# A change to a kernel

A Trainium2 kernel in raw Bass. Each change is traced through the code before it is run; then its result is given, and at the end why.

## The inputs

From the reference program:

~~~python
D_MODEL = 1024
BATCH = 1
SEQ = 512
DEPTH = 2
HEAD_DIM = 64
N_HEADS = D_MODEL // HEAD_DIM
A_KV_HEADS = 4
CMP_BLOCK = 32
CMP_STRIDE = 16
CMP_HIDDEN = 256
SEL_BLOCK = 64
N_SELECT = 16
WINDOW_A = 512
QUERY_BLOCK = 128
B_KV_HEADS = 2
WINDOW_B = 128
N_A_LAYERS = max(1, DEPTH // 2)
D_FF = 2816
CONV_WIDTH = 3
ROPE_THETA = 10000.0
EPS = 1e-6
NEG = -1e30
FORCE = 1e6
A_SPLIT = [N_HEADS * HEAD_DIM] + [A_KV_HEADS * HEAD_DIM] * 6 + [3 * N_HEADS]
A_IN_COLS = sum(A_SPLIT)
N_EVEN = (DEPTH + 1) // 2
N_ODD = DEPTH // 2
BLOCK = 128
A_HEADS = 8
A_KV_HEADS_2 = 2
A_GROUP = A_HEADS // A_KV_HEADS_2
A_HEAD_DIM = D_MODEL // 16
A_WINDOW = 128
A_WIDTH = A_HEADS * A_HEAD_DIM
A_KV_WIDTH = A_KV_HEADS_2 * A_HEAD_DIM
B_WIDTH = D_MODEL // 2
POOL_WINDOWS = (2, 4, 8, 16)
B_GROUPS = len(POOL_WINDOWS)
B_GROUP_DIM = B_WIDTH // B_GROUPS
EVEN_IN = A_WIDTH + 2 * A_KV_WIDTH + B_WIDTH
C_HEADS = 8
C_NOPE = 64
C_ROPE = 32
C_VDIM = 64
C_Q_RANK = D_MODEL // 4
D_BLOCKS = 8
def setup_inputs(seed=0):
    out = dict(first_inputs(seed))
    for name, value in second_inputs(seed + 1).items():
        if name != "x":
            out[name + "_2"] = value
    return out
def setup_inputs(seed=0):
    import zlib
    import numpy as np
    out = dict(_drawn_inputs(seed))
    spreads = {}
    factors = {'norm_attn': 5.98,
     'kv_norm': 8.0,
     'b_sinks': 13.401,
     'e_norm_mix_2': 4.47,
     'e_sink_2': 8.0,
     'e_pool_scale_2': 4.854,
     'o_norm_mix_2': 10.96,
     'o_g_cq_2': 42.315,
     'o_g_ckv_2': 47.186,
     'o_conv_b_2': 23.68,
     'o_lru_ba_2': 200.0,
     'o_lru_bx_2': 64.0,
     'final_norm_2': 23.195,
     'norm_mlp_2': 7.159}
    for name, (base, spread) in spreads.items():
        noise = np.random.default_rng([zlib.crc32(name.encode()), seed]).standard_normal(out[name].shape)
        drawn = base * np.exp(spread * noise) if base else spread * noise
        out[name] = jnp.asarray(drawn.astype(out[name].dtype))
    for name, factor in factors.items():
        out[name] = (out[name] * factor).astype(out[name].dtype)
    return out
~~~

## The kernel

This version passes the check below. Parts that the changes do not touch are left out, as marked.

~~~python
from contextlib import ExitStack
import numpy as np
import concourse.bass as bass
from concourse import mybir
F32 = mybir.dt.float32
F32R = mybir.dt.float32r
BF16 = mybir.dt.bfloat16
ALU = mybir.AluOpType
ACT = mybir.ActivationFunctionType
AX_X = mybir.AxisListType.X
P = 128
SEQ = 512
QT = SEQ // P
DM = 1024
KD = DM // P
HD = 64
# ... lines 17 to 19 left out
UNIT = 16 * P
# ... lines 21 to 28 left out
MLA_QK = MLA_NOPE + MLA_ROPE
LRU_TILES = 4
LRU_C = 8.0
# ... lines 32 to 84 left out
VEC, VEC_N = vector_columns()
# ... lines 86 to 102 left out
def build_program(nc, d, layers=LAYERS):
    first, n_units = unit_plan(layers)
    L_END = len(layers)
    with ExitStack() as ctx:
# ... lines 107 to 121 left out
        w_raw = [sb(f"w_raw{s}", [P, UNIT]) for s in range(2)]
        w_hi = [sb(f"w_hi{s}", [P, UNIT], F32R) for s in range(2)]
        w_lo = [sb(f"w_lo{s}", [P, UNIT], F32R) for s in range(2)]
        vec = sb("vec", [P, VEC_N])
        cos, sin = sb("cos", [P, SEQ]), sb("sin", [P, SEQ])
        rstd_b = sb("rstd_b", [P, SEQ])
        rstd_t = sb("rstd_t", [P, QT])
        rms_t = sb("rms_t", [P, QT])
        ident = sb("ident", [P, P])
        ident_b = sb("ident_b", [P, P], BF16)
        perm = sb("perm", [P, P])
# ... lines 133 to 138 left out
        ssum = sb("ssum", [P, SEQ])
# ... lines 140 to 143 left out
        lru_c = sb("lru_c", [P, 2, 8])
# ... lines 145 to 153 left out
        lru_work = [gates[:, k // 4, 8 * (k % 4):8 * (k % 4) + 8] for k in range(8)]
# ... lines 155 to 160 left out
        second = overlay(
# ... lines 162 to 171 left out
            size=0, before=half_mid,
        )
        mids = overlay(
            [("mid", [P, 2 * CHUNK, 2, SEQ], F32R)],
            [("cmp_x", [P, 2, 2, NSA_GROUPS, HALF_TOK], F32R)],
            size=2 * half_mid,
# ... lines 178 to 185 left out
        temps = overlay(
# ... lines 187 to 189 left out
             ("silu_a", [P, 2, SEQ], F32), ("ffn_y", [P, 2, SEQ], F32)],
            [("relu_z", [P, 2, 2, SEQ], F32), ("mlp_u", [P, 2, 2, SEQ], F32)],
            [("cmp_f", [P, 2, NSA_GROUPS, HALF_TOK], F32), ("kt", [P, 2, 2, SEQ], F32),
# ... lines 193 to 198 stand in the diff
            size=24 * 1024 + 32,
        )
        prob, prob_t, rope_t, zq = (temps[x] for x in ("prob", "prob_t", "rope_t", "zq"))
# ... lines 202 to 207 stand in the diff
        D = ctx.enter_context(nc.psum_tensor("D", [P, 4, SEQ], F32))
# ... lines 209 to 214 stand in the diff
        w_loaded = [sem("w_loaded0"), sem("w_loaded1")]
        w_high = sem("w_high")
        w_low = sem("w_low")
        w_used = sem("w_used")
        d_free = [sem("d_free0"), sem("d_free1")]
        xg_high = sem("xg_high")
# ... lines 221 to 226 stand in the diff
        ms_done = sem("ms_done")
        rms_done = sem("rms_done")
        rstd_done = sem("rstd_done")
        rstd_x = sem("rstd_x")
        rstd_in = sem("rstd_in")
# ... lines 232 to 273 left out
        lru_abs = sem("lru_abs")
        lru_exp = sem("lru_exp")
# ... lines 276 to 298 left out
        mla_out = sem("mla_out")
        mla_rot = sem("mla_rot")
# ... lines 301 to 307 stand in the diff
        pairs_before = totals(layers, {k: a * b for k, (a, b) in PAIRS.items()})
        rounds_before = totals(layers, {"nsa": 4})
        tiles_before = totals(layers, {"nsa": 8, "swa": 8, "even": 4, "odd": 4})
        qtiles_before = totals(layers, {"nsa": 8, "swa": 8, "even": 4})
        krope_before = totals(layers, {"nsa": 2, "swa": 1, "even": 1})
        v_before = totals(layers, {"swa": 1, "even": 1})
        staged_before = totals(layers, {k: n * PAIRS[k][1] for k, n in STAGES.items()})
        tables_before = totals(layers, {k: 1 for k in ROTARY})
        NAMES = {"nsa": ["norm_attn0"], "swa": ["norm_attn1"], "even": ["e_norm"], "odd": ["o_norm"],
                 "between": ["final1"],
# ... lines 318 to 323 stand in the diff
            return xg[:, k, 0, :], xg[:, k, 1, :]
        def x_kv(k):
# ... lines 326 to 357 left out
        def pair_of(kind, n, i=0):
# ... lines 359 to 362 left out
            if kind == "even":
                return window_pair(n, 3, {0: M_GE, 2: M_LE}, NSA_HEADS, i)
# ... lines 365 to 380 stand in the diff
                    sp.wait_ge(w_low, 2 * i + s - 1)
                    sp.dma_start(w_raw[s][:], d["weights"][2 * i + s]).then_inc(w_loaded[s], 16)
            if total % 2:
                sp.wait_ge(w_low, total - 2)
                sp.dma_start(w_raw[0][:], d["weights"][total - 1]).then_inc(w_loaded[0], 16)
            for t in range(KD // 2):
                sp.wait_ge(out_ready, t + 1)
                sp.dma_start(d["out"][:, 2 * t:2 * t + 2, :], h[:, 2 * t:2 * t + 2, :]).then_inc(out_done, 16)
# ... lines 389 to 395 stand in the diff
                return last
            def unit_arrives(u, i=0):
# ... lines 398 to 402 left out
            def project(u, x, outs=2, ks=KD, i=0, norm=None):
                unit_arrives(u, i)
                s = u % 2
                for o in range(outs):
                    for k in range(ks):
                        if norm is not None and o == 0 and k % 2 == 0:
                            pe.wait_ge(xg_low, 4 * splits_before[norm] + k // 2 + 1)
# ... lines 410 to 416 stand in the diff
                last.then_inc(ms_done, 1)
                pe.wait_ge(rstd_done, norm + 1)
                for t in range(QT):
                    last = nc.tensor.matmul(X[:, 2, span(t)], rstd_t[:, t:t + 1].to_broadcast([P, P]),
                                            ident[:, :], start=True, stop=True)
                last.then_inc(rstd_x, 1)
            def between(l, at):
                norm_sums(l)
            def feed_forward(l, kind, at):
                for name, count in PHASES[kind]:
                    u0 = at[name]
                    if name in INNER[kind]:
                        done = 0
                        if name == "in0":
                            project(u0, x_norm, norm=l)
                            norm_sums(l)
                            project(u0 + 1, x_norm)
                            done = 2
                        with pe.Fori(0, (count - done) // 2) as i:
                            for j in range(2):
                                project(u0 + done + j, x_norm, i=i)
                    else:
                        ks, slot, units = OUTER[kind][name]
                        pe.wait_ge(mid_low, inner_before[l] + units)
                        with pe.Fori(0, 2) as i:
                            for j in range(2):
                                project(u0 + j, x_mid(slot), ks=ks, i=i)
            def scores(kind, n, a, i):
# ... lines 445 to 448 left out
                for o, f in enumerate(halves):
                    last = nc.tensor.matmul(X[:, 2 * par + o, 0:cols], f["q"], f["keys"], start=True,
                                            stop=not f["masks"], skip_group_check=bool(f["masks"]) or f["sink"] is not None)
                for o, f in enumerate(halves):
                    for b, m in f["masks"]:
                        last = nc.tensor.matmul(X[:, 2 * par + o, span(b)], ident_b[:, :], m, start=False, stop=True,
                                                skip_group_check=True)
                if halves[0]["sink"] is not None:
                    for o, f in enumerate(halves):
                        last = nc.tensor.matmul(X[:, 2 * par + o, cols:cols + 1], ones_row[:, :], f["sink"],
# ... lines 459 to 519 left out
            def query_round(kind, l, u0, i):
                for j in range(2):
                    project(u0 + j, x_norm, outs=1, i=i)
                for j in range(2):
                    pe.wait_ge(d_free[(u0 + j) % 2], (u0 + j) // 2 + 1 + i)
                    nc.tensor.matmul(X[:, j, :], perm[:, :], zq[:, j, :], start=True, stop=True).then_inc(q_rot, 1)
# ... lines 526 to 535 left out
            def key_value(l, u, x, norm):
                unit_arrives(u)
                s = u % 2
                for k in range(KD):
                    if k % 2 == 0:
                        pe.wait_ge(xg_low, 4 * splits_before[norm] + k // 2 + 1)
# ... lines 542 to 548 left out
            def key_swap(l, u):
                pe.wait_ge(d_free[u % 2], u // 2 + 1)
                nc.tensor.matmul(X[:, 0, :], perm[:, :], kz2[:, :], start=True, stop=True).then_inc(k_rot, 1)
            def nsa(l, at):
# ... lines 553 to 616 left out
                nc.tensor.matmul(X[:, 0, 0:P], perm[:, :], kcz[:, :], start=True, stop=True).then_inc(cmp_rot, 1)
# ... lines 618 to 646 left out
            def odd(l, at):
# ... lines 648 to 666 left out
                for n, tiles in enumerate(((0, 1), (2,))):
                    pe.wait_ge(lat_sqd, n + 1)
                    for t in range(QT):
                        for k in tiles:
                            last = nc.tensor.matmul(X[:, 3, 4 * n + t:4 * n + t + 1], lat_sq[:, k, span(t)],
# ... lines 672 to 674 left out
                    for t in range(QT):
                        last = nc.tensor.matmul(X[:, n, span(t)], lat_r[:, 4 * n + t:4 * n + t + 1].to_broadcast([P, P]),
                                                ident[:, :], start=True, stop=True)
                    last.then_inc(lat_x, 1)
                nc.tensor.matmul(X[64:96, 2, :], perm_m[64:96, :], kr_z[64:96, :],
# ... lines 680 to 704 left out
                for n in range(4):
                    pe.wait_ge(mla_ready, max(1, n))
                    for j in range(2):
                        last = nc.tensor.matmul(X[64:96, 2 * (n % 2) + j, :], perm_m[64:96, :],
# ... lines 709 to 717 left out
            programs = {"between": between, "nsa": nsa, "swa": swa, "even": even, "odd": odd}
            for l, kind in enumerate(layers):
                if kind in INNER:
                    feed_forward(l, kind, first[l])
                else:
                    programs[kind](l, first[l])
# ... lines 724 to 730 stand in the diff
            def split_high(u, i=0):
                act.wait_ge(w_loaded[u % 2], 16 * (u // 2 + 1 + i))
                if not isinstance(i, int) or u >= 2:
                    act.wait_ge(w_used, u - 1 + 2 * i)
                copy(w_hi[u % 2][:], w_raw[u % 2][:]).then_inc(w_high, 1)
            def used(u, i=0):
                act.wait_ge(w_used, u + 1 + 2 * i)
            def gain_high(l, t):
                if layers[l] == "swa":
                    for j in range(2):
                        copy(mid[:, CHUNK + 2 * t + j, 0, :], h[:, 2 * t + j, :],
                             scale=vec[:, bass.ds(VEC["kv_norm"] + 2 * t + j, 1)])
                for j in range(2):
                    ins = copy(xg[:, 2 * t + j, 0, :], h[:, 2 * t + j, :],
                               scale=vec[:, bass.ds(GAIN[l] + 2 * t + j, 1)])
# ... lines 746 to 754 stand in the diff
                for name, tile in zip(names, (cos, sin)):
# ... lines 756 to 773 stand in the diff
                act.wait_ge(d_free[u % 2], u // 2 + 1 + i)
                for o in range(2):
                    c = tile + o * FFN_TILES + 2 * i
                    ins = nc.scalar.activation(conv_out[:, par, o, :], conv_in[:, par, o, 2:], ACT.Identity,
                                               scale=vec[:, bass.ds(w + c, 1)], bias=vec[:, bass.ds(b + c, 1)])
# ... lines 779 to 783 left out
            def mlp_unit(u, m, slot, i=0):
# ... lines 785 to 788 left out
                nc.scalar.activation(mlp_u[:, par], relu_z[:, par], ACT.Square).then_inc(act_step, 1)
                act.wait_ge(act_step, steps.tick())
                copy(mid[:, bass.ds(slot + 4 * i, 2), 0, :], mlp_u[:, par]).then_inc(mid_high, 1)
            def feed_forward(l, kind, at):
                for name, count in PHASES[kind]:
                    u0 = at[name]
                    if name in INNER[kind]:
                        slot, before = INNER[kind][name]
                        def unit(k, i=0):
                            if kind == "ffn":
                                if not isinstance(i, int) or k + 2 <= count:
                                    split_high(u0 + k + 2, i)
                                ffn_unit(l, u0 + k, conv_before[l] + before + k, slot + k, before + k, i)
                            else:
                                split_high(u0 + k + 1, i)
                                mlp_unit(u0 + k, inner_before[l] + before + k, slot + 2 * k, i)
                        done, tail = 0, 0
                        if kind == "ffn":
                            tail = 2
                            if name != "in0":
                                split_high(u0 + 1)
                        if name == "in0":
                            split_high(u0 + 1)
# ... lines 812 to 814 left out
                            else:
                                mlp_unit(u0, inner_before[l], slot)
# ... lines 817 to 819 left out
                        with act.Fori(0, times) as i:
# ... lines 821 to 861 left out
            def query_round(kind, l, u0, i):
                for j in range(2):
                    split_high(u0 + j + 1, i)
                    used(u0 + j, i)
                    copy(zq[:, j, :], D[:, 2 * ((u0 + j) % 2), :]).then_inc(d_free[(u0 + j) % 2], 1)
                if kind == "nsa":
                    r = rounds_before[l] + i + 1
                    act.wait_ge(c_shifted, r)
                    nc.scalar.activation(c_prob, c_shift, ACT.Exp).then_inc(c_exped, 1)
# ... lines 871 to 873 left out
            def values_out(l, u, bank):
                for t in range(QT):
                    ins = copy(va2[:, t, :, :], D[:, bank, span(t)].rearrange("p (g e) -> p g e", g=2),
                               scale=rstd_t[:, t:t + 1])
# ... lines 878 to 885 left out
            def nsa(l, at):
                load_tables(l)
                u = at["cmp_in"]
                copy(pos_x[:, 0, :], vec[:, VEC["cmp_pos"]:VEC["cmp_pos"] + 64]).then_inc(cmp_high, 1)
# ... lines 890 to 904 left out
                for t in range(QT):
                    s = (u + t // 2) % 2
                    ins = copy(vall[:, t], D[:, 2 * s + t % 2, :].rearrange("p (b g e) -> p b g e", b=2, g=4),
                               scale=rstd_t[:, t:t + 1])
# ... lines 909 to 914 left out
                for t in range(QT):
                    ins = nc.scalar.activation(gates[:, t, :], D[:, 2 * (u % 2), t * 64:t * 64 + 48], ACT.Sigmoid,
                                               scale=rstd_t[:, t:t + 1])
# ... lines 918 to 929 left out
                copy(kcz[:, :], X[:, 2, 0:P]).then_inc(cmp_z, 1)
                act.wait_ge(cmp_out, 2)
                copy(vc_all[:, :, :], X[:, 3, 0:4 * HD].rearrange("p (g e) -> p g e", g=4)).then_inc(cmp_z, 1)
# ... lines 933 to 957 left out
            def odd(l, at):
                load_tables(l, ("cos_m", "sin_m"))
                u = at["xr"]
                for n in range(2):
# ... lines 962 to 965 left out
                    for j in range(2):
                        t = 2 * n + j
                        ins = nc.scalar.activation(lru_x[:, t, :], xr_in[:, j, 2:2 + SEQ], ACT.Identity,
                                                   scale=vec[:, VEC["conv_w"] + 8 + t:VEC["conv_w"] + 9 + t],
# ... lines 970 to 980 left out
                for batch in range(2):
# ... lines 982 to 999 left out
                    for m in range(4):
# ... lines 1001 to 1005 left out
                        nc.scalar.activation(lru_w[:, 2 * m, :], lru_ri[:, m, 0, :], ACT.Exp, scale=lru_c[:, 0, c:c + 1])
                        nc.scalar.activation(lru_w[:, 2 * m + 1, :], lru_ri[:, m, 0, :], ACT.Tanh,
                                             scale=lru_c[:, 1, c:c + 1]).then_inc(lru_decay, 1)
# ... lines 1009 to 1015 left out
                split_high(at["cq"] + 1)
                act.wait_ge(d_free[at["cq"] % 2], at["cq"] // 2 + 1)
                nc.scalar.activation(lat_sq[:, 0:2, :], lat[:, 0:2, :], ACT.Square).then_inc(lat_sqd, 1)
                split_high(at["ckv"] + 1)
                act.wait_ge(d_free[at["ckv"] % 2], at["ckv"] // 2 + 1)
                nc.scalar.activation(lat_sq[:, 2, :], lat[:, 2, :], ACT.Square).then_inc(lat_sqd, 1)
                for n in range(2):
                    act.wait_ge(lat_ms, n + 1)
                    rms(lat_r[:, 4 * n:4 * n + 4], X[:, 3, 4 * n:4 * n + 4], P * (2 - n)).then_inc(lat_rms, 1)
# ... lines 1025 to 1029 left out
                split_high(u + 1)
                for head in range(MLA_HEADS):
# ... lines 1032 to 1035 left out
                    ins = copy(mla_q[0:MLA_QK, head, :], D[0:MLA_QK, 2 * (u % 2) + head % 2, :],
                               scale=float(MLA_QK) ** -0.5)
                    ins.then_inc(mla_z if head < 7 else d_free[u % 2], 1)
                u = at["ukv"]
                split_high(u + 1)
# ... lines 1041 to 1053 left out
                for head in range(MLA_HEADS):
                    ins = copy(mla_k[64:96, head, :], kr_z[64:96, :])
                ins.then_inc(kr_in, 1)
# ... lines 1057 to 1076 stand in the diff
                dve.wait_ge(dve_step, steps.tick())
            def f(ap):
                return ap.bitcast(F32)
            def low(out, x, high):
                return nc.vector.tensor_tensor(out, x, f(high), ALU.subtract)
            def split_low(u, i=0):
                dve.wait_ge(w_high, u + 1 + 2 * i)
                low(w_lo[u % 2][:], w_raw[u % 2][:], w_hi[u % 2][:]).then_inc(w_low, 1)
            def used(u, i=0):
                dve.wait_ge(w_used, u + 1 + 2 * i)
            def by_rstd(shape):
                return rstd_b[:, :].unsqueeze(1).to_broadcast(shape)
            def gain_low(l, t):
                dve.wait_ge(xg_high, 4 * splits_before[l] + 1 + t)
                if layers[l] == "swa":
                    for j in range(2):
                        nc.vector.scalar_tensor_tensor(
                            mid[:, CHUNK + 2 * t + j, 1, :], h[:, 2 * t + j, :],
                            vec[:, bass.ds(VEC["kv_norm"] + 2 * t + j, 1)],
                            f(mid[:, CHUNK + 2 * t + j, 0, :]), ALU.mult, ALU.subtract)
                for j in range(2):
                    ins = nc.vector.scalar_tensor_tensor(
                        xg[:, 2 * t + j, 1, :], h[:, 2 * t + j, :], vec[:, bass.ds(GAIN[l] + 2 * t + j, 1)],
                        f(xg[:, 2 * t + j, 0, :]), ALU.mult, ALU.subtract)
                ins.then_inc(xg_low, 1)
            def rstd(norm):
                dve.wait_ge(rms_done, norm + 1)
                nc.vector.reciprocal(rstd_t[:, :], rms_t[:, :]).then_inc(rstd_done, 1)
            def residual(u, t, i=0):
                used(u, i)
# ... lines 1107 to 1134 stand in the diff
                nc.vector.tensor_tensor(conv_in[:, par, :, 2:], D[:, 2 * s:2 * s + 2, :],
                                        by_rstd([P, 2, SEQ]), ALU.mult).then_inc(d_free[s], 1)
                if ahead:
                    split_low(u + 2, i)
                dve.wait_ge(conv_tap, n + 1 + 2 * i)
                for tap in (1, 0):
                    for o in range(2):
                        c = VEC[f"ffn_w{nth[l]}"] + 44 * tap + tile + o * FFN_TILES + 2 * i
                        out = conv_out[:, par, o, :]
                        ins = nc.vector.scalar_tensor_tensor(out, conv_in[:, par, o, tap:tap + SEQ],
                                                             vec[:, bass.ds(c, 1)], out, ALU.mult, ALU.add)
                    if tap == 1:
                        link(ins)
# ... lines 1148 to 1161 left out
            def feed_forward(l, kind, at):
                if kind == "ffn":
                    nc.vector.memset(conv_in[:, :, :, 0:2], 0.0)
                for name, count in PHASES[kind]:
                    u0 = at[name]
                    if name in INNER[kind]:
                        _, before = INNER[kind][name]
                        def unit(k, i=0, split=True):
                            if split and kind != "ffn":
                                split_low(u0 + k + 1, i)
                            if kind == "ffn":
                                ffn_unit(l, u0 + k, conv_before[l] + before + k, inner_before[l] + before + k,
                                         before + k, not isinstance(i, int) or k + 2 <= count, i)
                            else:
                                mlp_unit(u0 + k, inner_before[l] + before + k, i)
                        done, tail = 0, 0
                        if kind == "ffn":
                            tail = 2
                            if name != "in0":
                                split_low(u0 + 1)
                        if name == "in0":
                            split_low(u0 + 1)
                            rstd(l)
                            dve.wait_ge(rstd_in, l + 1)
                            unit(0, split=False)
                            unit(1)
                            done = 2
                        times = (count - done - tail) // 2
                        with dve.Fori(0, times) as i:
                            steps.enter(i, 2 if kind == "ffn" else 0)
# ... lines 1192 to 1196 left out
                    elif name != LAST_PHASE[kind]:
                        with dve.Fori(0, 2) as i:
                            for j in range(2):
                                split_low(u0 + j + 1, i)
                                residual(u0 + j, 2 * i + j, i)
                last_phase(l)
            def scale_tables(l):
                dve.wait_ge(tables_in, 32 * (tables_before[l] + 1))
                dve.wait_ge(rstd_in, l + 1)
                nc.vector.tensor_tensor(cos[:, :], cos[:, :], rstd_b[:, :], ALU.mult)
                link(nc.vector.tensor_tensor(sin[:, :], sin[:, :], rstd_b[:, :], ALU.mult))
            def attend(kind, l, i):
                count, a0 = PAIRS[kind][0], pairs_before[l]
                more = i * count
                per_tile = count // (4 if kind == "odd" else 2)
                for s in range(count + 4):
                    if s < count:
# ... lines 1214 to 1218 left out
                        nc.vector.tensor_reduce(neg_max[:, c:c + 2], X[:, c:c + 2, 0:width], AX_X, ALU.max,
                                                negate=True).then_inc(maxed, 1)
                    if 0 <= s - 1 < count:
# ... lines 1222 to 1225 left out
                        link(nc.vector.reciprocal(inv_sum[:, c:c + 2], row_sum[:, c:c + 2]))
# ... lines 1227 to 1246 left out
            def query_round(kind, l, u0, i):
                for j in range(2):
                    split_low(u0 + j + 1, i)
                for j in range(2):
                    dve.wait_ge(q_rot, qtiles_before[l] + 1 + j + 2 * i)
                    scale = HD ** -0.5
                    nc.vector.scalar_tensor_tensor(rope_t[:, 0, :], zq[:, j, :], scale, cos[:, :], ALU.mult, ALU.mult)
                    link(nc.vector.scalar_tensor_tensor(rope_t[:, 1, :], X[:, j, :], scale, sin[:, :],
# ... lines 1255 to 1358 left out
            def even(l, at):
# ... lines 1360 to 1365 left out
                for n in range(2):
# ... lines 1367 to 1375 left out
                    for j in range(2):
# ... lines 1377 to 1379 left out
                        while step < window:
                            length -= step
                            out = pool_s[:, k, 0:length]
                            link(nc.vector.tensor_tensor(out, sums[:, 0:length], sums[:, step:step + length], ALU.add))
# ... lines 1384 to 1386 left out
                        link(nc.vector.tensor_tensor(pool_s[:, k, 0:SEQ], sums[:, start:start + SEQ],
# ... lines 1388 to 1395 left out
                split_low(u + 1)
                dve.wait_ge(yb_high, 1)
                for g in range(4):
                    c = VEC["pool_scale"] + g
                    ins = nc.vector.scalar_tensor_tensor(mid[:, 4 + g, 1, :], X[:, g, :], vec[:, c:c + 1],
                                                         f(mid[:, 4 + g, 0, :]), ALU.mult, ALU.subtract)
                ins.then_inc(d_free[u % 2], 1)
                with dve.Fori(0, 2) as i:
# ... lines 1404 to 1407 left out
            def recurrence(l, at):
                work = lru_w[:, 8, :]
                for n in range(8):
                    t, way, m = n // 2, n % 2, n % 4
                    if m == 0:
                        for k in range(4):
                            a, th, b = lru_w[:, 2 * k, :], lru_w[:, 2 * k + 1, :], lru_ri[:, k, 1, :]
                            dve.wait_ge(lru_decay, n + k + 1)
                            link(nc.vector.tensor_tensor(work, a, a, ALU.mult))
                            nc.vector.scalar_tensor_tensor(th, work, 1.0, th, ALU.add, ALU.mult).then_inc(lru_square, 1)
                            link(nc.vector.tensor_tensor(b, b, lru_x[:, (n + k) // 2, :], ALU.mult))
                    a, root, b = lru_w[:, 2 * m, :], lru_w[:, 2 * m + 1, :], lru_ri[:, m, 1, :]
                    dve.wait_ge(lru_root, n + 1)
                    link(nc.vector.tensor_tensor(b, b, root, ALU.mult))
# ... lines 1422 to 1425 left out
                    if way:
                        dve.wait_ge(lru_used, n + 1)
                        link(nc.vector.tensor_tensor(work, lru_ri[:, m - 1, 0, :], lru_ri[:, m, 0, :], ALU.add))
                        nc.vector.tensor_tensor(lru_x[:, t, :], work, lru_g[:, t, :], ALU.mult).then_inc(yd_done, 1)
            def odd(l, at):
                nc.vector.memset(xr_in[:, :, 0:2], 0.0)
                nc.vector.memset(xr_in[:, :, SEQ + 2:], 0.0)
                for n in range(2):
                    u = at["xr"] + n
                    split_low(u + 1)
                    if n == 0:
                        rstd(l)
                        dve.wait_ge(rstd_in, l + 1)
                    used(u)
                    s = u % 2
                    nc.vector.tensor_tensor(xr_in[:, :, 2:2 + SEQ], D[:, 2 * s:2 * s + 2, :],
                                            by_rstd([P, 2, SEQ]), ALU.mult).then_inc(d_free[s], 1)
                    dve.wait_ge(lru_tap, n + 1)
                    for tap in (0, 1, 3):
                        for j in range(2):
                            t = 2 * n + j
                            c = VEC["conv_w"] + 4 * tap + t
                            ins = nc.vector.scalar_tensor_tensor(lru_x[:, t, :], xr_in[:, j, tap:tap + SEQ],
                                                                 vec[:, c:c + 1], lru_x[:, t, :], ALU.mult, ALU.add)
                        if tap < 3:
                            link(ins)
# ... lines 1452 to 1456 left out
                for n in range(2):
                    u = at["xg"] + n
                    split_low(u + 1)
# ... lines 1460 to 1465 left out
                split_low(at["lru"] + 1)
# ... lines 1467 to 1471 left out
                split_low(at["cq"] + 1)
# ... lines 1473 to 1477 left out
                split_low(at["ckv"] + 1)
# ... lines 1479 to 1481 left out
                nc.vector.tensor_tensor(lat[:, 2, :], D[:, 2 * s, :], rstd_b[:, :], ALU.mult)
                nc.vector.tensor_tensor(kr_z[64:96, :], D[64:96, 2 * s + 1, :], rstd_b[64:96, :],
                                        ALU.mult).then_inc(d_free[s], 1)
                for n, (tiles, gain) in enumerate((((0, 1), VEC["g_cq"]), ((2,), VEC["g_ckv"]))):
                    r = lat_r[:, 4 * n:4 * n + 4]
                    dve.wait_ge(lat_rms, n + 1)
                    nc.vector.reciprocal(r, r).then_inc(lat_rstd, 1)
                    dve.wait_ge(lat_x, n + 1)
                    for k, tile in enumerate(tiles):
                        ins = nc.vector.scalar_tensor_tensor(lat[:, tile, :], lat[:, tile, :],
                                                             vec[:, gain + k:gain + k + 1], X[:, n, :],
# ... lines 1493 to 1501 left out
                link(nc.vector.tensor_tensor(mla_t[r, 1, 0, :], X[r, 2, :], sin[r, :], ALU.mult))
                nc.vector.tensor_tensor(kr_z[r, :], mla_t[r, 0, 0, :], mla_t[r, 1, 0, :], ALU.add).then_inc(mla_ready, 1)
                dve.wait_ge(mla_ready, 1)
                split_low(at["uq"] + 1)
                split_low(at["ukv"] + 1)
                for n in range(4):
# ... lines 1508 to 1511 left out
                    link(nc.vector.tensor_tensor(mla_t[r, 1], X[r, 2 * (n % 2):2 * (n % 2) + 2, :],
                                                 sin[r, :].unsqueeze(1).to_broadcast(two), ALU.mult))
                    nc.vector.tensor_tensor(q, mla_t[r, 0], mla_t[r, 1], ALU.add).then_inc(mla_ready, 1)
# ... lines 1515 to 1553 stand in the diff
                pool.wait_ge(pool_step, steps.tick())
            def add_squares(t):
                link(nc.gpsimd.tensor_tensor(sq[:, :], h[:, t, :], h[:, t, :], ALU.mult))
                return nc.gpsimd.tensor_tensor(ssum[:, :], ssum[:, :], sq[:, :], ALU.add)
            def squares_of_last_phase(l):
                u0 = last_units(l)
                pool.wait_ge(ms_done, l + 1)
                link(nc.gpsimd.memset(ssum[:, :], 0.0))
                with pool.Fori(0, 2) as i:
                    steps.enter(i, 8)
                    for j in range(2):
                        pool.wait_ge(d_free[(u0 + j) % 2], (u0 + j) // 2 + 1 + i)
                        for k in range(2):
                            link(add_squares(4 * i + 2 * j + k))
                    steps.leave(2)
                nc.gpsimd.tensor_scalar(ssum[:, :], ssum[:, :], 1.0, None, ALU.mult).then_inc(sq_done, 1)
# ... lines 1570 to 1586 left out
                    nc.gpsimd.tensor_copy(out, in_).then_inc(staged, 1)
            def rounds(kind, l):
                stage(kind, l, 0)
# ... lines 1590 to 1608 stand in the diff
                        if name not in INNER[kind]:
                            continue
                        slot, before = INNER[kind][name]
                        with pool.Fori(0, count // 2) as i:
# ... lines 1613 to 1616 left out
                elif kind != "odd":
# ... lines 1618 to 1620 left out
                        pool.wait_ge(cmp_z, 2)
                        pool.wait_ge(gate_ready, 1)
# ... lines 1623 to 1629 stand in the diff
    units = []
    def add(*parts):
# ... lines 1632 to 1637 left out
    def add_out(w, ks=KD):
# ... lines 1639 to 1643 left out
    for kind in layers:
        if kind == "nsa":
            w = x["a_w_in"][0]
            q, kc, vc, ks, vs, kw, vw, gl = np.split(w, np.cumsum([DM] + [256] * 6), axis=1)
            for part in (kc, vc, ks, kw):
                add(unit_of(part, 2, KD))
# ... lines 1650 to 1659 left out
            for t in range(8):
                add(unit_of(q[:, t * P:(t + 1) * P], 1, KD))
            add_out(x["a_w_out"][0])
        elif kind == "swa":
            w = x["b_w_kv"]
            add(unit_of(w[:, :P], 1, KD), moving(w[:, P:]))
            for t in range(8):
                add(unit_of(x["b_w_q"][0][:, t * P:(t + 1) * P], 1, KD))
            add_out(x["b_w_out"][0])
        elif kind == "even":
            w = x["e_w_in_2"][0]
            add(unit_of(w[:, 512:640], 1, KD), moving(w[:, 640:768]))
            for n in range(2):
                add(unit_of(w[:, 768 + 256 * n:1024 + 256 * n], 2, KD))
            add(*x["e_w_pool_2"][0])
            for t in range(4):
                add(unit_of(w[:, t * P:(t + 1) * P], 1, KD))
# ... lines 1677 to 1793 left out
def lay_out(x, layers=LAYERS):
# ... lines 1795 to 1816 left out
~~~

## The check

Each version is built for the chip and then run in the instruction-level simulator with its race detector on. The run must end, and the outputs must be finite and agree with the reference within bounds. A version can fail by a data race, a semaphore race, a deadlock, NaN or inf, wrong values, a read of memory that it has not written, or a refusal by the build. The simulator fills memory that was never written with NaN and refuses most reads of bytes that still belong to an earlier tile.

## Change 1, to the kernel above

~~~diff
--- before.py
+++ after.py
@@ -193,6 +193,7 @@
              ("hid", [P, 2, 2, P], F32), ("kcz", [P, P], F32), ("kct", [P, 2, P], F32)],
             [("lru_w", [P, 9, SEQ], F32), ("xg_z", [P, 2, SEQ], F32)],
             [("xr_in", [P, 2, SEQ + 4], F32)],
+            [("sq_all", [P, KD, SEQ], F32)],
             [("mla_t", [P, 2, 2, SEQ], F32), ("lat_sq", [P, 3, SEQ], F32), ("kr_z", [P, SEQ], F32),
              ("lat", [P, 3, SEQ], F32)],
             [("p_", [P, 2, 2, SEQ], F32), ("pt_", [P, 2, 2, SEQ], F32), ("mla_v", [P, QT, MLA_HEADS, HD], F32)],
@@ -202,6 +203,7 @@
         conv_in, conv_out, silu_a, ffn_y = (temps[x] for x in ("conv_in", "conv_out", "silu_a", "ffn_y"))
         relu_z, mlp_u = temps["relu_z"], temps["mlp_u"]
         cmp_f, kt, hid, kcz, kct = (temps[x] for x in ("cmp_f", "kt", "hid", "kcz", "kct"))
+        sq_all = temps["sq_all"]
         xr_in, xg_z, lru_w = (temps[x] for x in ("xr_in", "xg_z", "lru_w"))
         mla_t, lat_sq, kr_z, lat, mla_v = (temps[x] for x in ("mla_t", "lat_sq", "kr_z", "lat", "mla_v"))
         c_shift, c_prob, c_prob_t = rope_t[:, 0, :], rope_t[:, 1, :], zq[:, 0, :]
@@ -209,6 +211,8 @@
         X = ctx.enter_context(nc.psum_tensor("X", [P, 4, SEQ], F32))
         def sem(name):
             return ctx.enter_context(nc.semaphore(name))
+        vec_in = sem("vec_in")
+        x_in = [sem(f"x_in{t}") for t in range(4)]
         consts_in = sem("consts_in")
         tables_in = sem("tables_in")
         counts_in = sem("counts_in")
@@ -221,6 +225,8 @@
         xg_low = sem("xg_low")
         h_scaled = sem("h_scaled")
         sq_done = sem("sq_done")
+        squared = sem("squared")
+        sums_in = sem("sums_in")
         pool_step = sem("pool_step")
         dve_step = sem("dve_step")
         act_step = sem("act_step")
@@ -301,7 +307,7 @@
         mla_ready = sem("mla_ready")
         kr_in = sem("kr_in")
         block = ctx.enter_context(nc.Block())
-        N_CONST = 2 + 15
+        N_CONST = 14
         splits_before = totals(layers, {kind: 1 for kind in PHASES if kind != "between"})
         inner_before = totals(layers, {"ffn": FFN_TILES, "mlp": MLP_TILES // 2})
         conv_before = totals(layers, {"ffn": FFN_TILES})
@@ -318,6 +324,9 @@
                  "ffn": ["norm_ffn0", "norm_ffn1"], "mlp": ["norm_mlp0", "norm_mlp1"]}
         nth = [layers[:l].count(kind) for l, kind in enumerate(layers)]
         GAIN = [VEC[NAMES[kind][nth[l]]] for l, kind in enumerate(layers)] + [VEC["final"]]
+        def wide_norm(norm):
+            return norm in (0, L_END) or layers[norm] == "between" or layers[norm - 1] == "between"
+        wide_before = [sum(wide_norm(m) for m in range(n)) for n in range(L_END + 1)]
         def last_units(l):
             return first[l][LAST_PHASE[layers[l]]]
         def x_norm(k):
@@ -365,16 +374,17 @@
             return mla_pair(n)
         @block.sync
         def _(sp):
-            for t in range(2):
-                sp.dma_start(h[:, 4 * t:4 * t + 4, :], d["x"][:, 4 * t:4 * t + 4, :]).then_inc(consts_in, 16)
-            for name, tile in (("vec", vec), ("ident", ident), ("ident_b", ident_b), ("perm", perm),
+            sp.dma_start(vec[:], d["vec"]).then_inc(vec_in, 16)
+            sp.dma_start(w_raw[0][:], d["weights"][0]).then_inc(w_loaded[0], 16)
+            for t in range(4):
+                sp.dma_start(h[:, 2 * t:2 * t + 2, :], d["x"][:, 2 * t:2 * t + 2, :]).then_inc(x_in[t], 16)
+            sp.dma_start(w_raw[1][:], d["weights"][1]).then_inc(w_loaded[1], 16)
+            for name, tile in (("ident", ident), ("ident_b", ident_b), ("perm", perm),
                                ("perm_m", perm_m), ("masks", masks), ("ones_col", ones_col),
                                ("ones_row", ones_row), ("sinks", sinks), ("w2k", w2k), ("w2v", w2v),
                                ("cos_c", cos_c), ("sin_c", sin_c), ("mask_c", mask_c), ("has_cmp", has_cmp),
                                ):
                 sp.dma_start(tile[:], d[name]).then_inc(consts_in, 16)
-            for s in range(2):
-                sp.dma_start(w_raw[s][:], d["weights"][s]).then_inc(w_loaded[s], 16)
             total = n_units + 1
             with sp.Fori(1, total // 2) as i:
                 for s in range(2):
@@ -389,7 +399,6 @@
             sp.wait_ge(out_done, 16 * (KD // 2))
         @block.tensor
         def _(pe):
-            pe.wait_ge(consts_in, 16 * N_CONST)
             def product(out, w, x, start, stop):
                 for k, (a, b) in enumerate(((0, 0), (0, 1), (1, 0))):
                     last = nc.tensor.matmul(out, w[a], x[b], start=start and k == 0, stop=stop and k == 2)
@@ -410,7 +419,12 @@
                         last = product(D[:, 2 * s + o, :], columns(s, (o * ks + k) * P), x(k), k == 0, k == ks - 1)
                 last.then_inc(w_used, 1)
             def norm_sums(norm):
-                pe.wait_ge(sq_done, norm + 1)
+                if norm == 0:
+                    pe.wait_ge(consts_in, 16 * N_CONST)
+                if wide_norm(norm):
+                    pe.wait_ge(sums_in, wide_before[norm] + 1)
+                else:
+                    pe.wait_ge(sq_done, norm - wide_before[norm] + 1)
                 for t in range(QT):
                     last = nc.tensor.matmul(X[:, 3, t:t + 1], ssum[:, span(t)], ones_col[:, :],
                                             start=True, stop=True)
@@ -724,7 +738,7 @@
             norm_sums(L_END)
         @block.scalar
         def _(act):
-            act.wait_ge(consts_in, 16 * N_CONST)
+            act.wait_ge(vec_in, 16)
             steps = Steps()
             def copy(out, in_, **more):
                 return nc.scalar.activation(out, in_, ACT.Copy, **more)
@@ -746,9 +760,14 @@
                 ins.then_inc(xg_high, 1)
             def rms(out, sums, n):
                 return nc.scalar.activation(out, sums, ACT.Sqrt, scale=1.0 / n, bias=vec[:, VEC["eps"]:VEC["eps"] + 1])
+            def square(t):
+                nc.scalar.activation(sq_all[:, 2 * t:2 * t + 2, :], h[:, 2 * t:2 * t + 2, :],
+                                     ACT.Square).then_inc(squared, 1)
             def rstd_copy(norm):
                 act.wait_ge(ms_done, norm + 1)
                 rms(rms_t[:, :], X[:, 3, 0:QT], DM).then_inc(rms_done, 1)
+                if norm == L_END or layers[norm] == "between":
+                    return
                 act.wait_ge(rstd_x, norm + 1)
                 copy(rstd_b[:, :], X[:, 2, :]).then_inc(rstd_in, 1)
             def load_tables(l, names=("cos", "sin")):
@@ -756,18 +775,24 @@
                     act.dma_start(tile[:], d[name]).then_inc(tables_in, 16)
             def last_phase(l):
                 u0 = last_units(l)
-                with act.Fori(0, 2) as i:
-                    for j in range(2):
-                        split_high(u0 + j + 1, i)
-                        if l + 1 < L_END and layers[l + 1] != "between":
+                if l + 1 < L_END and layers[l + 1] != "between":
+                    with act.Fori(0, 2) as i:
+                        for j in range(2):
+                            split_high(u0 + j + 1, i)
                             act.wait_ge(d_free[(u0 + j) % 2], (u0 + j) // 2 + 1 + i)
                             gain_high(l + 1, 2 * i + j)
+                    return
+                for n in range(4):
+                    split_high(u0 + n + 1)
+                    act.wait_ge(d_free[(u0 + n) % 2], (u0 + n) // 2 + 1)
+                    square(n)
             def between(l, at):
                 rstd_copy(l)
                 for t in range(KD // 2):
                     act.wait_ge(h_scaled, t + 1)
                     if l + 1 < L_END:
                         gain_high(l + 1, t)
+                        square(t)
             def ffn_unit(l, u, f, slot, tile, i=0):
                 par = f % 2
                 w, b = VEC[f"ffn_w{nth[l]}"] + 88, VEC[f"ffn_b{nth[l]}"]
@@ -1057,20 +1082,23 @@
                 attend("odd", l, 0)
                 last_phase(l)
             split_high(0)
-            act.wait_ge(lru_abs, 1)
-            nc.scalar.activation(lru_work[1], lru_work[0], ACT.Exp, scale=-1.0).then_inc(lru_exp, 1)
             for t in range(KD // 2):
+                act.wait_ge(x_in[t], 16)
                 gain_high(0, t)
+            for t in range(KD // 2):
+                square(t)
             programs = {"between": between, "nsa": nsa, "swa": swa, "even": even, "odd": odd}
             for l, kind in enumerate(layers):
                 if kind in INNER:
                     feed_forward(l, kind, first[l])
                 else:
                     programs[kind](l, first[l])
+                if l == 0:
+                    act.wait_ge(lru_abs, 1)
+                    nc.scalar.activation(lru_work[1], lru_work[0], ACT.Exp, scale=-1.0).then_inc(lru_exp, 1)
             rstd_copy(L_END)
         @block.vector
         def _(dve):
-            dve.wait_ge(consts_in, 16 * N_CONST)
             steps = Steps()
             def link(ins):
                 ins.then_inc(dve_step, 1)
@@ -1107,28 +1135,42 @@
                 s = u % 2
                 tiles = h[:, bass.ds(2 * t, 2), :]
                 nc.vector.tensor_tensor(tiles, D[:, 2 * s:2 * s + 2, :], tiles, ALU.add).then_inc(d_free[s], 1)
+            def sum_squares(norm, t):
+                dve.wait_ge(squared, 4 * wide_before[norm] + t + 1)
+                if t == 0:
+                    return
+                link(nc.vector.tensor_tensor(sq_all[:, 0:2, :], sq_all[:, 0:2, :], sq_all[:, 2 * t:2 * t + 2, :], ALU.add))
+                if t == 3:
+                    nc.vector.tensor_tensor(ssum[:, :], sq_all[:, 0, :], sq_all[:, 1, :], ALU.add).then_inc(sums_in, 1)
             def last_phase(l):
                 u0 = last_units(l)
-                with dve.Fori(0, 2) as i:
-                    for j in range(2):
-                        split_low(u0 + j + 1, i)
-                        residual(u0 + j, 2 * i + j, i)
-                        if l + 1 < L_END and layers[l + 1] != "between":
-                            gain_low(l + 1, 2 * i + j)
+                ahead = 1
+                for n in range(4):
+                    if n + ahead <= 4:
+                        split_low(u0 + n + ahead)
+                    if wide_norm(l + 1) and n:
+                        sum_squares(l + 1, n - 1)
+                    residual(u0 + n, n)
+                    if l + 1 < L_END and layers[l + 1] != "between":
+                        gain_low(l + 1, n)
+                if wide_norm(l + 1):
+                    sum_squares(l + 1, 3)
             def scale_h(l, t):
                 for k in (2 * t, 2 * t + 1):
                     c = GAIN[l] + k
-                    ins = nc.vector.scalar_tensor_tensor(h[:, k, :], h[:, k, :], vec[:, c:c + 1], rstd_b[:, :],
+                    ins = nc.vector.scalar_tensor_tensor(h[:, k, :], h[:, k, :], vec[:, c:c + 1], X[:, 2, :],
                                                          ALU.mult, ALU.mult)
                 return ins
             def between(l, at):
                 rstd(l)
-                dve.wait_ge(rstd_in, l + 1)
+                dve.wait_ge(rstd_x, l + 1)
                 for t in range(KD // 2):
                     scale_h(l, t).then_inc(h_scaled, 1)
                 if l + 1 < L_END:
                     for t in range(KD // 2):
                         gain_low(l + 1, t)
+                    for t in range(KD // 2):
+                        sum_squares(l + 1, t)
             def ffn_unit(l, u, n, m, tile, ahead, i=0):
                 par, s = n % 2, u % 2
                 used(u, i)
@@ -1515,39 +1557,44 @@
                     dve.wait_ge(mla_ready, n + 2)
                 attend("odd", l, 0)
                 last_phase(l)
-            lam = vec[:, VEC["lru_lam"]:VEC["lru_lam"] + 8]
-            minus, plus = lru_c[:, 0, :], lru_c[:, 1, :]
-            size, e, s2, z, z2, p, top, rest = lru_work
-            nc.vector.scalar_tensor_tensor(size, lam, -1.0, lam, ALU.mult, ALU.max).then_inc(lru_abs, 1)
+            def lru_constants():
+                lam = vec[:, VEC["lru_lam"]:VEC["lru_lam"] + 8]
+                minus, plus = lru_c[:, 0, :], lru_c[:, 1, :]
+                size, e, s2, z, z2, p, top, rest = lru_work
+                nc.vector.scalar_tensor_tensor(size, lam, -1.0, lam, ALU.mult, ALU.max).then_inc(lru_abs, 1)
+                nc.vector.tensor_scalar(top, lam, -1.0, 0.0, ALU.mult, ALU.max)
+                dve.wait_ge(lru_exp, 1)
+                link(nc.vector.tensor_scalar(s2, e, 2.0, None, ALU.add))
+                link(nc.vector.reciprocal(rest, s2))
+                link(nc.vector.tensor_tensor(z, e, rest, ALU.mult))
+                link(nc.vector.tensor_tensor(z2, z, z, ALU.mult))
+                link(nc.vector.tensor_scalar(p, z2, 1.0 / 17, None, ALU.mult))
+                for k in range(15, 1, -2):
+                    link(nc.vector.scalar_tensor_tensor(p, p, 1.0 / k, z2, ALU.add, ALU.mult))
+                link(nc.vector.scalar_tensor_tensor(p, p, 1.0, z, ALU.add, ALU.mult))
+                link(nc.vector.scalar_tensor_tensor(p, p, 2.0, top, ALU.mult, ALU.add))
+                nc.vector.tensor_scalar(minus, p, -LRU_C, None, ALU.mult)
+                link(nc.vector.tensor_scalar(plus, p, LRU_C, None, ALU.mult))
             split_low(0)
             for t in range(KD // 2):
                 gain_low(0, t)
-            nc.vector.tensor_scalar(top, lam, -1.0, 0.0, ALU.mult, ALU.max)
-            dve.wait_ge(lru_exp, 1)
-            link(nc.vector.tensor_scalar(s2, e, 2.0, None, ALU.add))
-            link(nc.vector.reciprocal(rest, s2))
-            link(nc.vector.tensor_tensor(z, e, rest, ALU.mult))
-            link(nc.vector.tensor_tensor(z2, z, z, ALU.mult))
-            link(nc.vector.tensor_scalar(p, z2, 1.0 / 17, None, ALU.mult))
-            for k in range(15, 1, -2):
-                link(nc.vector.scalar_tensor_tensor(p, p, 1.0 / k, z2, ALU.add, ALU.mult))
-            link(nc.vector.scalar_tensor_tensor(p, p, 1.0, z, ALU.add, ALU.mult))
-            link(nc.vector.scalar_tensor_tensor(p, p, 2.0, top, ALU.mult, ALU.add))
-            nc.vector.tensor_scalar(minus, p, -LRU_C, None, ALU.mult)
-            link(nc.vector.tensor_scalar(plus, p, LRU_C, None, ALU.mult))
+            for t in range(KD // 2):
+                sum_squares(0, t)
+            dve.wait_ge(consts_in, 16 * N_CONST)
             programs = {"between": between, "nsa": nsa, "swa": swa, "even": even, "odd": odd}
             for l, kind in enumerate(layers):
                 if kind in INNER:
                     feed_forward(l, kind, first[l])
                 else:
                     programs[kind](l, first[l])
+                if l == 0:
+                    lru_constants()
             rstd(L_END)
-            dve.wait_ge(rstd_in, L_END + 1)
+            dve.wait_ge(rstd_x, L_END + 1)
             for t in range(KD // 2):
                 scale_h(L_END, t).then_inc(out_ready, 1)
         @block.gpsimd
         def _(pool):
-            pool.wait_ge(consts_in, 16 * N_CONST)
             steps = Steps()
             def link(ins):
                 ins.then_inc(pool_step, 1)
@@ -1590,19 +1637,9 @@
                 with pool.Fori(0, PAIRS[kind][1] - 1) as i:
                     pool.wait_ge(pv_done, pairs_before[l] + PAIRS[kind][0] * (i + 1))
                     stage(kind, l, i + 1)
-            link(nc.gpsimd.memset(ssum[:, :], 0.0))
-            for t in range(KD):
-                link(add_squares(t))
-            nc.gpsimd.tensor_scalar(ssum[:, :], ssum[:, :], 1.0, None, ALU.mult).then_inc(sq_done, 1)
             for l, kind in enumerate(layers):
                 at = first[l]
                 if kind == "between":
-                    pool.wait_ge(ms_done, l + 1)
-                    link(nc.gpsimd.memset(ssum[:, :], 0.0))
-                    for t in range(KD):
-                        pool.wait_ge(h_scaled, t // 2 + 1)
-                        link(add_squares(t))
-                    nc.gpsimd.tensor_scalar(ssum[:, :], ssum[:, :], 1.0, None, ALU.mult).then_inc(sq_done, 1)
                     continue
                 if kind in INNER:
                     for name, count in PHASES[kind]:
@@ -1623,7 +1660,8 @@
                     else:
                         pool.wait_ge(v_ready, v_before[l + 1])
                     rounds(kind, l)
-                squares_of_last_phase(l)
+                if not wide_norm(l + 1):
+                    squares_of_last_phase(l)
 def unit_of(w, outs, ks):
     return w.reshape(ks, P, outs, P).transpose(1, 2, 0, 3).reshape(P, outs * ks * P)
 def pack_weights(x, layers):
~~~

### Trace

1. Hunks, in order.
- `sq_all` [P, 8, 512] F32 joins the `temps` overlay as its own alternative.
- `vec_in`, `x_in[0..3]`, `squared` and `sums_in` are new semaphores. `N_CONST` goes from 17 to 14.
- `wide_norm` and `wide_before` are new.
- The sync queue loads `vec`, weight 0, four `h` pieces, weight 1, then the constants.
- The PE, DVE and Pool opening waits on `consts_in` go; PE waits in `norm_sums(0)`, DVE before its layer loop, and ACT waits on `vec_in`.
- `norm_sums` chooses `sums_in` or `sq_done`.
- ACT gains `square`; `rstd_copy` returns early for the final norm and for "between"; `last_phase` is partly unrolled.
- DVE gains `sum_squares`; `scale_h` reads `X[:, 2, :]`; `between` and the end wait on `rstd_x`.
- The LRU constants (`lru_work` in `gates`) move after layer 0.
- Pool drops its opening sums, its "between" sums and the wide last phases.

2. Constants. The remaining list is ident, ident_b, perm, perm_m, masks, ones_col, ones_row, sinks, w2k, w2v, cos_c, sin_c, mask_c, has_cmp: 14 transfers. `16 * N_CONST` is 224, which is the full total, so the wait is exact.

3. Does anything read `h` or `vec` early? ACT does `act.wait_ge(vec_in, 16)` and `act.wait_ge(x_in[t], 16)` before `gain_high(0, t)`. Each of these semaphores has one DMA, so 16 means landed. DVE's `gain_low(0, t)` waits on `xg_high`, which follows ACT's waits. `square(t)` comes after all four `x_in` waits. Weights 0 and 1 keep their own `w_loaded` increments. These reads are covered.

4. Space of `sq_all`: 8 * 512 * 4 = 16384 bytes per partition, in an overlay of 24 * 1024 + 32 = 24608. The overlay does not grow.

5. The overlay's other occupants. ACT writes `sq_all` for norm 0 before any layer; the last DVE read of it carries `sums_in`, which leads to PE `ms_done` and ACT's `rstd_copy(0)`. Parts of `nsa` that might touch `temps` before that are left out, so only this chain is established. In a wide last phase, `square(n)` waits on `d_free` from `residual(n)`, which waits on the PE unit, and that PE phase waited on `mid_low` for the finished inner products. The printed chain orders the earlier `temps` use of the feed-forward.

6. Sum counts. `NAMES` has kinds nsa, swa, even, odd, one "between", two ffn and two mlp. `LAYERS` itself is left out; the order consistent with them is nsa, ffn, swa, ffn, between, even, mlp, odd, mlp, so `L_END` = 9. Wide norms are 0, 4, 5, 9 and `wide_before` is 0,1,1,1,1,2,3,3,3,3. `sums_in` waits are 1, 2, 3, 4 and `squared` targets start at 1, 5, 9, 13. `sq_done` waits for norms 1, 2, 3, 6, 7, 8 are 1 to 6, matching Pool's six remaining calls. These agree.

7. Does the unrolled last phase block? At n, ACT does `split_high(u0+n+1)`, which waits `w_used` for unit u0+n-1, then waits `d_free` from `residual(n)`. DVE does `split_low(u0+n+1)`, then `sum_squares(l+1, n-1)`, which needs ACT's `square(n-1)`, then `residual(n)`. For n=0 no square is needed; for n=1, `square(0)` needs `residual(0)`, already issued. At n=3, `split_high(u0+4)` needs unit u0+2 done, whose weights DVE split at n=1. The chain always points backward, so it advances.

8. Ownership of `ssum`. DVE writes it for norm 4 after `rstd(3)` has followed PE's `ms_done`; Pool's next write, for norm 6, does `pool.wait_ge(ms_done, l + 1)` with l=5. Each writer follows the previous reader.

9. `scale_h` operands: `h` in SBUF, a [P,1] scalar, `X[:, 2, :]` in PSUM. The Trainium skill's PSUM page allows VectorE one PSUM tensor input, and there is one. `dve.wait_ge(rstd_x, l + 1)` follows the last matmul into that bank. PE's next `X[:, 2]` write waits on `rstd_done` for norm 5, later on DVE than `scale_h`. No collision there.

10. The LRU move. DVE raises `lru_abs` after layer 0; ACT waits for it after its own layer 0, then raises `lru_exp`. Neither needs something later from the other. `gates` readers in nsa are partly left out; DVE's residuals wait on output units fed by the gated result.

11. What else did the skipped copy in `rstd_copy` provide? The new lines are `if norm == L_END or layers[norm] == "between":` / `return`, and they stand before `copy(rstd_b[:, :], X[:, 2, :]).then_inc(rstd_in, 1)`. So norm 4 no longer writes `rstd_b`, and no longer raises `rstd_in`. Is any wait on `rstd_in` indexed by layer? `between` itself moved to `rstd_x`. But `scale_tables` keeps `dve.wait_ge(rstd_in, l + 1)`, `feed_forward` keeps `dve.wait_ge(rstd_in, l + 1)` and `odd` keeps it too.

12. Run the count. Norms 0, 1, 2, 3 raise `rstd_in` to 1, 2, 3, 4, meeting waits 1 to 4. Norm 4 adds nothing. Norm 5 raises it to 5. A layer-5 consumer needs `rstd_in >= 6`. The value is 5. The next increment belongs to norm 6: ACT's `rstd_copy(6)` needs `ms_done` 7, for which PE needs `sq_done` 4 from Pool's `squares_of_last_phase(5)`. That waits on `d_free` from layer 5's DVE residuals, which stand behind the blocked DVE wait. The loop is closed.

13. Could the order of layers rescue this? The body of `even` around its norm is left out. If its wait were absent, the next mlp needs 7 with six increments, and `odd` needs 8 with seven; both of those waits are printed. Any norm consumer after "between" is one short. The printed code has no other increment of `rstd_in`, and the diff adds none.

14. Can a neighbouring semaphore be short the same way? `rms_done`, `rstd_done`, `rstd_x` and `ms_done` are still raised for every norm, since the return comes after `rms_done` and PE is unconditional. Only `rstd_in` is short. At `L_END` the skipped increment has no waiter, because the end uses `rstd_x`.

15. Weighing. The layers up to "between" trace through without a printed race. After it, DVE waits for a count that cannot arrive, on every schedule; ACT, PE and Pool then stall on DVE. The forecast is a deadlock in the first layer after "between" that waits on `rstd_in` at `l + 1`.

Verdict before the run: it deadlocks (chance of passing: 3 in 100).

### Result

The version deadlocked.

~~~text
DeadlockException: Deadlock detected!
simulate(): machine quiescent with 9 timeline(s) still parked — deadlock:
  Core 0: DVE waits for ACT, ACT waits for DVE.
  The program has branches, so an instruction said to be still to come may never run.
  Core 0: DVE is stuck at I-11440 (TensorTensor, kernel.py:1248): rstd_in (Sem128) is 5 and must be >= 6. ACT I-8798 (Activation, kernel.py:744) would add 1, but comes 101 instructions after I-8538, where ACT is stuck; 2 more instructions would add to it.
  Core 0: ACT is stuck at I-8538 (Activation, kernel.py:744): pool_in (Sem167) is 0 and must be >= 1. DVE I-11461 (TensorTensor, kernel.py:1431) would add 1, but comes 14 instructions after I-11440, where DVE is stuck; 3 more instructions would add to it.
  Core 0: SP is stuck at I-13688 (FusedRegOps, just before kernel.py:392): w_low (Sem111) is 106 and must be >= 107. DVE I-11453 (TensorTensor, kernel.py:1109) would add 1, but comes 10 instructions after I-11440, where DVE is stuck; 57 more instructions would add to it.
  Core 0: PL is stuck at I-13139 (EventSemaphore, just before kernel.py:1634): k_ready (Sem138) is 3 and must be >= 4. DVE I-11450 (TensorTensor, kernel.py:1327) would add 1, but comes 8 instructions after I-11440, where DVE is stuck.
  Core 0: PE is stuck at I-3625 (EventSemaphore, just before kernel.py:404): w_low (
~~~

## Trying a fix

Steps 11 to 13 found this fault: DVE's line shows `rstd_in` at 5 and needing 6, in `scale_tables` of layer 5, one short since "between" returns early. The waits must count only the norms that raise it, `splits_before[l] + 1`; `feed_forward` and `odd` carry the same slip.

~~~diff
--- before.py
+++ after.py
@@ -1225,5 +1225,5 @@
                             split_low(u0 + 1)
                             rstd(l)
-                            dve.wait_ge(rstd_in, l + 1)
+                            dve.wait_ge(rstd_in, splits_before[l] + 1)
                             unit(0, split=False)
                             unit(1)
@@ -1245,5 +1245,5 @@
             def scale_tables(l):
                 dve.wait_ge(tables_in, 32 * (tables_before[l] + 1))
-                dve.wait_ge(rstd_in, l + 1)
+                dve.wait_ge(rstd_in, splits_before[l] + 1)
                 nc.vector.tensor_tensor(cos[:, :], cos[:, :], rstd_b[:, :], ALU.mult)
                 link(nc.vector.tensor_tensor(sin[:, :], sin[:, :], rstd_b[:, :], ALU.mult))
@@ -1478,5 +1478,5 @@
                     if n == 0:
                         rstd(l)
-                        dve.wait_ge(rstd_in, l + 1)
+                        dve.wait_ge(rstd_in, splits_before[l] + 1)
                     used(u)
                     s = u % 2
~~~

`splits_before` skips "between", so layers 0 to 3 still wait for 1 to 4, and layers 5 to 8 wait for 5 to 8, each raised by that layer's own copy into `rstd_b`. No wait becomes too low. Two risks remain: a left-out wait on `rstd_in` at `l + 1`, and a second fault in the layers that the deadlock hid, above all around `sq_all` in the overlay. Neither shows in the printed lines, so a pass is likely. Chance of passing: 82 in 100.

The patched version passed the check.

The pass confirms that the three waits, taken together, can now be met; no run tested one hunk alone, and the patched version was not run on a chip. The patch cures the fault: each wait asks for the count that its own layer's copy brings. It adds no order and gives up no part of the change; the early return for "between" stays. The run found no left-out wait to mend.

## Why change 1 failed

The rule comes from the code: a `wait_ge` count must not exceed the increments that can be made while the wait has not yet passed, so a target of `l + 1` with one increment a norm holds only while every norm up to `l` raises the semaphore. Before the change the copy in `rstd_copy` ran for every norm, so `l + 1` matched.

A chip would hang too (not run): the Trainium skill's page on debugging hangs names unsatisfiable semaphore waits as a usual cause.

The trace in hindsight. Steps 11 and 12 decided it, and both hold.

Step 6 inferred the layer order and step 13 left open whether layer 5 waits; the message settles that layer 5 does. Step 12 closed the loop through Pool's `squares_of_last_phase(5)`; the message shows an earlier link, ACT at `pool_in`, whose wait lines are left out.

Steps 5, 9 and 10 rested partly on left-out lines; in the pass of the patched version the simulator found no fault there. No second fault showed.

To carry over. When a change makes one producer skip a semaphore increment for some layers, recount every wait on that semaphore whose target is computed from the layer index, starting with the skipped layer itself.
